# A change to a kernel

A Trainium2 kernel in Tile. Each change is traced through the code before it is run; then its result is given, and at the end why.

## The inputs

From the reference program:

~~~python
D_MODEL = 2048
BATCH = 1
SEQ = 256
DEPTH = 2
SGU_CHUNK = 128
SGU_GROUPS = 8
SGU_HEAD = 128
SGU_WIDTH = SGU_GROUPS * SGU_HEAD
MLA_HEADS = 8
MLA_Q_RANK = 512
MLA_KV_RANK = 512
MLA_NOPE = 128
MLA_ROPE = 64
MLA_V = 128
ROPE_THETA = 10000.0
ATTN_BLOCK = 128
HYB_IN = 2 * SGU_WIDTH + MLA_Q_RANK + MLA_KV_RANK + MLA_ROPE
HYB_MIX = SGU_WIDTH + MLA_HEADS * MLA_V
SSM_INNER = 2 * D_MODEL
SSM_HEAD_DIM = 64
SSM_HEADS = SSM_INNER // SSM_HEAD_DIM
SSM_GROUPS = 8
SSM_STATE = 128
SSM_CONV = 5
SSM_CHUNK = 256
SSM_CONV_CH = SSM_INNER + 2 * SSM_GROUPS * SSM_STATE
SSM_IN = SSM_INNER + SSM_CONV_CH + 2 * SSM_HEADS
FFN_HIDDEN = 4 * D_MODEL
N_EVEN = (DEPTH + 1) // 2
N_ODD = DEPTH // 2
EPS = 1e-6
kernel_name = 'hybrid_gmlp_mla_mamba2_adaln_encoder'
_first_inputs = setup_inputs
~~~

The reference program's inputs, by name, type and shape:

~~~text
x: float32 [1, 256, 2048]
c: float32 [1, 2048]
positions: int32 [1, 256]
ada_w: float32 [2, 2048, 12288]
ada_b: float32 [2, 12288]
norm_mix_g: float32 [2, 2048]
norm_ffn_g: float32 [2, 2048]
ffn_w1: float32 [2, 2048, 8192]
ffn_w2: float32 [2, 8192, 2048]
hyb_w_in: float32 [1, 2048, 3136]
sgu_norm_g: float32 [1, 1024]
sgu_w: float32 [1, 8, 128, 128]
sgu_b: float32 [1, 8, 128]
mla_q_norm_g: float32 [1, 512]
mla_kv_norm_g: float32 [1, 512]
mla_w_uq: float32 [1, 512, 1536]
mla_w_ukv: float32 [1, 512, 2048]
hyb_w_out: float32 [1, 2048, 2048]
ssm_w_in: float32 [1, 2048, 10368]
ssm_conv_w: float32 [1, 5, 6144]
ssm_conv_b: float32 [1, 6144]
ssm_dt_bias: float32 [1, 2, 64]
ssm_a_log: float32 [1, 2, 64]
ssm_d: float32 [1, 64]
ssm_norm_g: float32 [1, 4096]
ssm_w_out: float32 [1, 4096, 2048]
final_norm_g: float32 [2048]
~~~

## The kernel

This version passes the check below. Parts that the changes do not touch are left out, as marked.

~~~python
import math
from contextlib import ExitStack
import concourse.bass as bass
import concourse.tile as tile
from concourse import mybir
from concourse._compat import with_exitstack
F32 = mybir.dt.float32
F32R = mybir.dt.float32r
I32 = mybir.dt.int32
AF = mybir.ActivationFunctionType
ALU = mybir.AluOpType
AX = mybir.AxisListType
P = 128
S = 256
D = 2048
HALF = D // 2
KT = D // P
EPS = 1e-6
HEADS = 8
SCALE = (128 + 64) ** -0.5
GELU_C = math.sqrt(2.0 / math.pi)
PC = {}
_o = 0
for _n, _w in (
    ("mix0", 16), ("mix1", 16), ("ffn0", 16), ("ffn1", 16), ("fin", 16),
    ("sgu", 8), ("qn", 4), ("kvn", 4), ("dtb", 1), ("alog", 1),
    ("cw", 240), ("cb", 48), ("d", 32), ("sn", 32), ("adab", 192),
):
    PC[_n] = (_o, _o + _w)
    _o += _w
NPRM = _o
CC = {"ident": (0, 128), "rot": (128, 256), "invf": (256, 257), "tf": (257, 769), "tb": (769, 1281)}
NCST = 1281
SH1, SC1, G1, SH2, SC2, G2 = range(6)
ON_PE = (0, G1)
BY_TILE = ((0, SC1), (0, SH1), *((l, j) for l in range(2) for j in (SC2, SH2, G2)))
@with_exitstack
def tile_trunk(
# ... lines 39 to 47 left out
    bs: bass.AP,
    ada: bass.AP,
    w_st: bass.AP,
    w_hyb: bass.AP,
# ... lines 52 to 56 left out
):
    nc = tc.nc
    keep = ctx.enter_context(tc.tile_pool(name="keep", bufs=1))
    acts = {"A": ctx.enter_context(tc.tile_pool(name="actA", bufs=16))}
    wp = ctx.enter_context(tc.tile_pool(name="wp", bufs=3))
    ev = ctx.enter_context(tc.tile_pool(name="ev", bufs=9))
    pso = ctx.enter_context(tc.tile_pool(name="pso", bufs=4, space=bass.MemoryType.PSUM))
    ps1 = ctx.enter_context(tc.tile_pool(name="ps1", bufs=1, space=bass.MemoryType.PSUM))
    psm = ctx.enter_context(tc.tile_pool(name="psm", bufs=3, space=bass.MemoryType.PSUM))
    dram = ctx.enter_context(tc.tile_pool(name="dram", bufs=1, space=bass.MemoryType.DRAM))
    def sc(dt=F32):
        return ev.tile([P, S], dt, name="s")
    def bank():
        return psm.tile([P, 2 * S], F32, name="m")
    def pair():
        return acts["B"].tile([P, 2, S], F32, name="B")
    def flat(a):
        return a.rearrange("p a t -> p (a t)")
    cT = keep.tile([P, KT], F32, name="cT")
    nc.sync.dma_start(cT, cT_d)
    cst = keep.tile([P, 257], F32, name="cst")
# ... lines 78 to 81 left out
    x = keep.tile([P, KT, S], F32, name="x")
    for i in range(4):
        nc.sync.dma_start(x[:, 4 * i:4 * i + 4, :], xT[:, 4 * i:4 * i + 4, :])
    prm = keep.tile([P, NPRM], F32, name="prm")
    nc.sync.dma_start(prm, prm_d)
    for l, j in BY_TILE:
        if j in (SC1, SC2):
            v = prm[:, PC["adab"][0] + (l * 6 + j) * KT:PC["adab"][0] + (l * 6 + j + 1) * KT]
            nc.vector.tensor_scalar(v, v, 1.0, None, op0=ALU.add)
    def pr(name, i=None, n=1):
        a, b = PC[name]
        return prm[:, a:b] if i is None else prm[:, a + i:a + i + n]
    avg = {}
    for n in (D, 512):
        avg[n] = keep.tile([P, P], F32, name=f"avg{n}")
        nc.vector.memset(avg[n], 1.0 / n)
    epsc = keep.tile([P, 2], F32, name="epsc")
# ... lines 99 to 101 left out
    nc.scalar.activation(condT := keep.tile([P, KT], F32, name="condT"), cT, AF.Tanh, scale=0.5)
    nc.vector.scalar_tensor_tensor(condT, condT, 1.0, cT, op0=ALU.add, op1=ALU.mult)
    nc.vector.tensor_scalar(condT, condT, 0.5, None, op0=ALU.mult)
    def spread_cond(pool):
        cond = pool.tile([P, D], F32, name="cond")
        nc.gpsimd.dma_start(cond, cr_d[0].partition_broadcast(P))
        for i in range(4):
            v = cond[:, i * 512:(i + 1) * 512]
            pc = bank()
            nc.scalar.activation(pc, v, AF.Tanh, scale=0.5)
            nc.vector.scalar_tensor_tensor(v, pc, 1.0, v, op0=ALU.add, op1=ALU.mult)
        return cond
# ... lines 114 to 118 left out
    def more(*pools):
        for name, r in rings.items():
            r[1:] = [(wp, 3)] + [(pool, n[name]) for pool, n in pools if n.get(name)]
        stream["look"] = sum(n for _, n in rings["whi"][1:]) - 1
    def slot(name, width, dt=F32):
        i, pools = rings[name][0], rings[name][1:]
        rings[name][0] += 1
        i %= sum(n for _, n in pools)
        for pool, n in pools:
            if i < n:
                return pool.tile([P, width], dt, name=name, bufs=n)
            i -= n
    more()
    def load(src):
        raw = slot("raw", D)
        nc.sync.dma_start(raw, src)
        return raw
    def next_half():
# ... lines 137 to 147 left out
        if not st["cur"]:
            ada_units()
    def chunk():
        stream["used"] += 1
        return 2 * stream["used"] - 2
    def cut(w, a, n):
        st = stream
        i = w + a // HALF
        while len(st["halves"]) <= i + st["look"] and (st["cur"] or st["next"] < len(st["src"])):
            next_half()
        hi, lo = st["halves"][i]
        a %= HALF
        return hi[:, a:a + n], lo[:, a:a + n]
    def mm(o, w, s, act, first, last, clear=True):
        if o.shape[-1] == S:
            hi, lo = cut(w, s * P, P)
            for n, (a, b) in enumerate(((hi, 0), (hi, 1), (lo, 0))):
                nc.tensor.matmul(
                    o, a, act[:, b, :], start=clear and first and n == 0, stop=last and n == 2,
                    skip_group_check=True,
                )
            return
        mm_hi(o, w, s, act, first)
        mm_lo(o, w, s, act, last)
    def mm_hi(o, w, s, act, first):
        nc.tensor.matmul(o, cut(w, s * P, P)[0], flat(act), start=first, stop=False, skip_group_check=True)
    def mm_lo(o, w, s, act, last):
        nc.tensor.matmul(
            o[:, :S], cut(w, s * P, P)[1], act[:, 0, :], start=False, stop=last, skip_group_check=True
        )
    def acc_tile():
        return pso.tile([P, 2 * S], F32, name="o")
    def spare_bank():
        return ps1.tile([P, 2 * S], F32, name="p1")
# ... lines 182 to 197 left out
    def gemm4(hl, n=None, spare=True, feed=None, hook=None, single=False):
        os = [spare_bank() if spare and m == 0 else acc_tile() for m in range(4)]
        if single:
            os = [o[:, :S] for o in os]
# ... lines 202 to 220 left out
    def gemm16(hl, feed):
        banks = [spare_bank()] + [acc_tile() for _ in range(4)] + [bank() for _ in range(3)]
        os = [b[:, i * S:(i + 1) * S] for b in banks for i in range(2)]
        for k in range(KT):
            feed(k)
            w = chunk()
            for m in range(16):
                mm(os[m], w, m, hl[k], k == 0, k == KT - 1, m % 2 == 0)
        return os
    def total(o, bias=None, scale=None, out=None):
        if o.shape[-1] == S:
            r = sc() if out is None else out
            if bias is not None:
                nc.scalar.activation(r, o, AF.Identity, bias=bias)
            elif scale is not None:
                nc.scalar.activation(r, o, AF.Copy, scale=scale)
            else:
                nc.scalar.copy(r, o)
            return r
        b = sc()
        if bias is not None:
            nc.scalar.activation(b, o[:, S:], AF.Identity, bias=bias)
        elif scale is not None:
            nc.scalar.activation(b, o[:, S:], AF.Copy, scale=scale)
        else:
            nc.scalar.copy(b, o[:, S:])
        r = sc() if out is None else out
        if scale is not None:
            nc.vector.scalar_tensor_tensor(r, o[:, :S], scale, b, op0=ALU.mult, op1=ALU.add)
        else:
            nc.vector.tensor_tensor(r, o[:, :S], b, op=ALU.add)
        return r
    def split_into(hl, a):
        nc.scalar.copy(hl[:, 0, :], a)
        nc.vector.tensor_tensor(hl[:, 1, :], a, hl[:, 0, :].bitcast(F32), op=ALU.subtract)
        return hl
    def split(a, tag, pool=None):
        return split_into((pool or acts[tag]).tile([P, 2, S], F32R, name=tag), a)
    mod = {(l, j): keep.tile([P, KT], F32, name=f"mod{l}{j}") for l in range(2) for j in range(6)}
    state = {"todo": [], "rate": 0.0, "due": 0.0, "cond": None, "row": None, "pin": 0, "hold": None}
    def ada_unit(l, j, t):
        m = mod[l, j]
        raw = load(ada[(l * 6 + j) * KT + t])
        if (l, j) == ON_PE and t < KT // 2:
            if t == 0:
                state["row"] = spare_bank()
            for i in range(4):
                nc.tensor.matmul(
                    state["row"][32 * i:32 * i + 1, :], condT[:, 2 * t + i // 2:2 * t + i // 2 + 1], raw[:, i * 512:(i + 1) * 512],
                    start=t == 0, stop=t == KT // 2 - 1, skip_group_check=True,
                )
            if t == KT // 2 - 1:
                rows = state["rows"]()
                nc.gpsimd.memset(rows, 0.0)
                for i in range(4):
                    nc.scalar.copy(flat(rows)[32 * i:32 * i + 1, :], state["row"][32 * i:32 * i + 1, :])
                pt = bank()
                for i in range(4):
                    nc.tensor.transpose(pt[:, i * P:(i + 1) * P], flat(rows)[:, i * P:(i + 1) * P], ident)
                v = m[:, 0:KT // 2].rearrange("p (r b) -> p b r", b=4)
                pv = pt.rearrange("p (b d r q) -> p b d r q", b=4, d=2, q=32)
                for d, other in enumerate((pr("adab", (l * 6 + j) * KT, KT // 2).rearrange("p (r b) -> p b r", b=4), v)):
                    nc.vector.tensor_tensor(v, pv[:, :, d, :, 0], other, op=ALU.add)
            return
        if state["hold"] is None:
            ada_sum(l, j, t, raw)
        else:
            state["hold"].append((l, j, t, raw))
    def ada_sum(l, j, t, raw):
        m = mod[l, j]
        ins = nc.vector.scalar_tensor_tensor(
            raw, raw, 0.5, state["cond"], op0=ALU.mult, op1=ALU.mult, accum_out=m[:, t:t + 1]
        )
        if state["pin"]:
            state["pin"] -= 1
            tc.keep_in_program_order(ins)
        if t == KT - 1 and (l, j) not in BY_TILE:
            t0 = KT // 2 if (l, j) == ON_PE else 0
            nc.vector.tensor_tensor(m[:, t0:], m[:, t0:], pr("adab", (l * 6 + j) * KT + t0, KT - t0), op=ALU.add)
    def ada_queue(js, over, skip=0):
        state["todo"] += js
        state["rate"] = len(state["todo"]) / over
        state["due"] = -skip * state["rate"]
    def ada_units():
        state["due"] += state["rate"]
        while state["due"] >= 1.0 and state["todo"]:
            state["due"] -= 1.0
            ada_unit(*state["todo"].pop(0))
    def ada_held():
        held, state["hold"] = state["hold"] or [], None
        for u in held:
            ada_sum(*u)
    def ada_flush():
        while state["todo"]:
            ada_unit(*state["todo"].pop(0))
    def units(*js):
        return [(l, j, t) for l, j in js for t in range(KT)]
    def gains(l, name, j):
        g = keep.tile([P, KT], F32, name=f"gs{l}{name}")
        nc.vector.scalar_tensor_tensor(g, mod[l, j], 1.0, pr(name), op0=ALU.add, op1=ALU.mult)
        return g
    def sumsq(a, acc, first):
        if first:
            nc.scalar.activation(acc, a, AF.Square)
            return
        sq = sc()
        nc.scalar.activation(sq, a, AF.Square)
        nc.vector.tensor_tensor(acc, acc, sq, op=ALU.add)
    def tables():
        tc.keep_in_program_order(nc.scalar.preload_act_table_set("natural_log_exp_and_others"))
    def rsqrts(rs, vs, eps):
        for r, v in zip(rs, vs):
            nc.scalar.activation(r, v, AF.Ln, bias=eps)
        for r in rs:
            nc.scalar.activation(r, r, AF.Exp, scale=-0.5)
        for r, v in zip(rs, vs):
            t = sc()[:, :r.shape[-1]]
            nc.vector.scalar_tensor_tensor(t, v, eps, r, op0=ALU.add, op1=ALU.mult)
            nc.vector.scalar_tensor_tensor(t, t, -0.5, r, op0=ALU.mult, op1=ALU.mult)
            nc.vector.scalar_tensor_tensor(r, t, 1.5, r, op0=ALU.add, op1=ALU.mult)
    def colmean(parts, n):
        ms = bank()[:, :S]
        for i, a in enumerate(parts):
            nc.tensor.matmul(ms, avg[n], a, start=i == 0, stop=i == len(parts) - 1, skip_group_check=True)
        return ms
    def rms(parts, n):
        r = ev.tile([P, S], F32, name="rstd", bufs=1)
        rsqrts([r], [colmean(parts, n)], eps1)
        return r
    def xstats():
        return keep.tile([P, 2, S], F32, name="xacc", tag="xacc", bufs=1)
    def xstat(acc, t):
        if t == KT - 1:
            tc.keep_in_program_order(nc.vector.tensor_tensor(acc[:, 1, :], x[:, t, :], x[:, t, :], op=ALU.mult))
        else:
            sumsq(x[:, t, :], acc[:, 0, :], t == 0)
    def h_tile(t, r, gs, sh, fast=False):
        n = sc()
        nc.vector.tensor_tensor(n, x[:, t, :], r, op=ALU.mult)
        h = acts["A"].tile([P, 2, S], F32R, name="A")
        if fast:
            nc.scalar.activation(h[:, 0, :], n, AF.Identity, bias=sh, scale=gs)
            nc.vector.tensor_scalar(n, n, gs, sh, op0=ALU.mult, op1=ALU.add)
            nc.vector.tensor_tensor(h[:, 1, :], n, h[:, 0, :].bitcast(F32), op=ALU.subtract)
            return h
        nc.scalar.activation(n, n, AF.Identity, bias=sh, scale=gs)
        return split_into(h, n)
    def feeder(acc, cols):
        r = rms([acc[:, 0, :], acc[:, 1, :]], D)
        state["pin"] = 3
        hl = []
        def feed(k):
            if k == 1:
                ada_held()
            while len(hl) < min(k + 4, KT):
                t = len(hl)
                hl.append(h_tile(t, r, *cols(t), t < 2))
        return hl, feed
    def need(l, j, t):
        if (l, j, t) in state["todo"]:
            state["todo"].remove((l, j, t))
            ada_unit(l, j, t)
    def bias(l, j, t):
        i = (l * 6 + j) * KT + t
        return pr("adab")[:, i:i + 1]
    def by_tile(l, name, jc, jh, t):
        need(l, jc, t)
        need(l, jh, t)
        gs, sh = mod[l, jc][:, t:t + 1], mod[l, jh][:, t:t + 1]
        nc.vector.scalar_tensor_tensor(gs, gs, bias(l, jc, t), pr(name, t), op0=ALU.add, op1=ALU.mult)
        nc.vector.tensor_tensor(sh, sh, bias(l, jh, t), op=ALU.add)
        return gs, sh
    def columns(gs, sh):
        return lambda t: (gs[:, t:t + 1], sh[:, t:t + 1])
    def add_x(t, o, g):
        for i in range(o.shape[-1] // S):
            nc.vector.scalar_tensor_tensor(
                x[:, t, :], o[:, i * S:(i + 1) * S], g[:, t:t + 1], x[:, t, :], op0=ALU.mult, op1=ALU.add
            )
    def ffn(l, hl, feed, acc, rest, over, then=None, extra=(), done=lambda: None):
        g2 = mod[l, G2]
        with ExitStack() as es:
            fp = es.enter_context(tc.tile_pool(name="fp", bufs=1))
            b2 = None
            more(*extra, (fp, dict(raw=1, whi=1, wlo=1)))
            for half in range(2):
                hid = []
                def f1(o):
                    t = total(o)
                    nc.vector.scalar_tensor_tensor(t, t, 0.0, t, op0=ALU.max, op1=ALU.mult)
                    hid.append(split(t, "B") if len(hid) < 16 else split(t, "B2", b2))
                os = []
                if half == 0:
# ... lines 414 to 416 left out
                    b2 = es.enter_context(tc.tile_pool(name="b2", reuse_waits="tile", bufs=16))
                    ada_queue(units((l, G2)) + rest, over)
                for o in os:
                    f1(o)
                for m in range(len(os), 32):
                    f1(gemm(hl))
                for m in range(KT):
                    if half == 0:
                        need(l, G2, m)
                        nc.vector.tensor_tensor(g2[:, m:m + 1], g2[:, m:m + 1], bias(l, G2, m), op=ALU.add)
                    if half == 1 and m == KT - 1:
                        tables()
                        more()
                    add_x(m, gemm(hid, half == 1 and m == KT - 1), g2)
                    if half == 1:
                        xstat(acc, m)
                        if then is not None:
                            then(m)
    def rotary(cos, sin, pi_):
# ... lines 436 to 441 left out
        nc.vector.tensor_scalar(k, k, magic, None, op0=ALU.subtract)
        rest, e = 2.0 * math.pi, 5
        for i in range(4):
            part = math.floor(rest * 2.0 ** e) / 2.0 ** e if i < 3 else rest
            nc.vector.scalar_tensor_tensor(ang, k, -part, ang, op0=ALU.mult, op1=ALU.add)
            rest -= part
            e += 8
        lim = 3.1415925
# ... lines 450 to 456 left out
    def start(cos, sin, first, pool):
        with tc.tile_pool(name="sp", reuse_waits="tile", bufs=1) as sp:
            more((pool, dict(raw=3)), (sp, dict(raw=4)))
            pairs = []
            for i in range(8):
                sq = sp.tile([P, 2, S], F32, name="sq", bufs=3) if i else sp.tile([P, 2, S], F32, name="sq0")
                nc.scalar.activation(sq, x[:, 2 * i:2 * i + 2, :], AF.Square)
                pairs.append(sq)
                if i:
                    nc.vector.tensor_tensor(pairs[0], pairs[0], sq, op=ALU.add)
            r = rms([pairs[0][:, 0, :], pairs[0][:, 1, :]], D)
            hl, h32 = [], []
            def feed(k):
                while len(hl) < min(k + 2, KT):
                    t = len(hl)
                    gs, sh = by_tile(0, "mix0", SC1, SH1, t)
                    n = sp.tile([P, S], F32, name="h32", bufs=4)
                    nc.vector.tensor_tensor(n, x[:, t, :], r, op=ALU.mult)
                    nc.scalar.activation(n, n, AF.Identity, bias=sh, scale=gs)
                    h32.append(n)
                    hl.append(split(n, "A"))
            pi_ = sp.tile([P, S], I32, name="pi", bufs=1)
            nc.gpsimd.dma_start(pi_, pos[0].partition_broadcast(P))
            ov = [[bank(), bank()], [bank(), spare_bank()]]
            oq = [o[:, i * S:(i + 1) * S] for o in [acc_tile() for _ in range(4)] for i in range(2)]
            for kt in range(KT):
                feed(kt)
                if kt == 4:
                    rotary(cos, sin, pi_)
                if kt == KT - 2:
                    state["todo"] = first
                    for _ in range(3):
                        ada_unit(*state["todo"].pop(0))
                w = load(w_st[kt])
                for ch in range(2):
                    for tt in range(2):
                        nc.tensor.matmul(
                            ov[tt][ch], h32[kt][:, tt * P:(tt + 1) * P], w[:, ch * 512:(ch + 1) * 512],
                            start=kt == 0, stop=kt == KT - 1, skip_group_check=True,
                        )
                if kt == KT - 1:
                    more((pool, dict(raw=3)))
                    for _ in range(3):
                        next_half()
                for m in range(8):
                    nc.tensor.matmul(
                        oq[m], w[:, (8 + m) * P:(9 + m) * P], h32[kt],
                        start=kt == 0 and m % 2 == 0, stop=kt == KT - 1, skip_group_check=True,
                    )
        return hl, ov, oq
    def hybrid(acc, pool):
        cos = pool.tile([P, S], F32, name="cos")
        sin = pool.tile([P, S], F32, name="sin")
        gate = units((0, G1))
        rest = [(0, j, t) for t in range(KT) for j in (SC2, SH2)]
        gate = [gate[i // 2 + 8 * (i % 2)] for i in range(16)]
        first, rest = rest[:3], rest[3:]
        while gate:
            first += gate[:2] + rest[:1]
            gate, rest = gate[2:], rest[1:]
        first += rest
        state["todo"] = units((0, SC1), (0, SH1))
        hl, ov, oq = start(cos, sin, first, pool)
        acts["B"] = ctx.enter_context(tc.tile_pool(name="actB", reuse_waits="tile", bufs=16))
        state["rate"] = 1.0
        with ExitStack() as es:
            hp = es.enter_context(tc.tile_pool(name="hp", reuse_waits="tile", bufs=1))
            ht = es.enter_context(tc.tile_pool(name="ht", reuse_waits="tile", bufs=2))
            g1 = mod[0, G1]
            def t512():
                return ht.tile([P, 2, S], F32, name="t512", bufs=3)
            state["rows"] = t512
            accq = hp.tile([P, S], F32, name="accq")
            acck = hp.tile([P, S], F32, name="acck")
            def latent(o, t, a, name):
                r = o
                sumsq(r, a, t == 0)
                hlt = acts["B"].tile([P, 2, S], F32R, name="B")
                g = pr(name, t)
                nc.scalar.activation(hlt[:, 0, :], r, AF.Copy, scale=g)
                nc.vector.scalar_tensor_tensor(
                    hlt[:, 1, :], r, g, hlt[:, 0, :].bitcast(F32), op0=ALU.mult, op1=ALU.subtract
                )
                return hlt
            qlat = [latent(oq[t], t, accq, "qn") for t in range(4)]
            klat = [latent(oq[4 + t], t, acck, "kvn") for t in range(4)]
            wst = [flat(pair()) for _ in range(2)]
            bst = [flat(pair()) for _ in range(2)]
            for i in range(2):
                nc.gpsimd.dma_start(wst[i], wsT[:, i * 512:(i + 1) * 512])
                nc.gpsimd.dma_start(bst[i], bs[i * 512:(i + 1) * 512].partition_broadcast(P))
            vg = [[flat(pair()) for _ in range(2)] for _ in range(2)]
            for tt in range(2):
                for ch in range(2):
                    nc.scalar.copy(vg[tt][ch], ov[tt][ch])
            def rope(dst, q):
                rq = bank()[:, :S]
                nc.tensor.matmul(rq, rot, q, start=True, stop=True)
                t = sc()
                nc.vector.tensor_tensor(t, rq, sin, op=ALU.mult)
                nc.vector.tensor_tensor(dst, q, cos, op=ALU.mult)
                nc.vector.tensor_tensor(dst, dst, t, op=ALU.add)
            def gelu2(dst, src, n):
                a = sc() if n == S else flat(t512())
                nc.scalar.activation(a, src, AF.Square, scale=math.sqrt(0.044715))
                nc.vector.scalar_tensor_tensor(a, a, 1.0, src, op0=ALU.add, op1=ALU.mult)
                nc.scalar.activation(a, a, AF.Tanh, scale=GELU_C)
                nc.vector.scalar_tensor_tensor(dst, a, 1.0, src, op0=ALU.add, op1=ALU.mult)
            mv = hp.tile([P, 2, 2], F32, name="mv")
            rv = hp.tile([P, 2], F32, name="rv")
            sts = [hp.tile([P, 2, 6], F32, name=f"st{tt}") for tt in range(2)]
            def v_gelu(tt, ch):
                gelu2(vg[tt][ch], vg[tt][ch], 512)
                nc.vector.bn_stats(sts[tt][:, ch, :], vg[tt][ch])
                if ch == 1:
                    nc.vector.bn_aggr(mv[:, tt, :], sts[tt])
            rq, rk = accq, acck
            rkc = hp.tile([P, 2], F32, name="rkc")
            def norms():
                pm = bank()
                nc.tensor.matmul(pm[:, 0:S], avg[512], accq, start=True, stop=True)
                nc.tensor.matmul(pm[:, S:], avg[512], acck, start=True, stop=True)
                pk = bank()
                for tt in range(2):
                    nc.tensor.matmul(
                        pk[:, tt:tt + 1], acck[:, tt * P:(tt + 1) * P], avg[512][:, 0:1], start=True, stop=True
                    )
                rsqrts([rq, rk, rkc], [pm[:, 0:S], pm[:, S:], pk[:, 0:2]], eps1)
                rsqrts([rv], [mv[:, :, 1]], epsc[:, 1:2])
            def v_norm(tt, ch):
                nc.vector.tensor_scalar(
                    vg[tt][ch], vg[tt][ch], mv[:, tt, 0:1], rv[:, tt:tt + 1], op0=ALU.subtract, op1=ALU.mult
                )
            ug = []
            for g in range(8):
# ... lines 592 to 596 left out
                t = hp.tile([P, S], F32, name=f"u{g}")
# ... lines 598 to 604 left out
            kAB = hp.tile([P, 2, S], F32, name="kAB")
# ... lines 606 to 610 left out
            def half_a():
                if not slots:
                    t = acts["A"].tile([P, 2, S], F32, name="A")
                    slots.extend([t[:, 0, :], t[:, 1, :]])
                return slots.pop(0)
            def low_rank(lat):
                w = chunk()
                for i in range(4):
                    o = acc_tile()
                    o = o[:, :S]
                    for kt in range(4):
                        hi, lo = cut(w, (i * 4 + kt) * P, P)
                        for n, (a, b) in enumerate(((hi, 0), (hi, 1), (lo, 0))):
                            nc.tensor.matmul(
                                o, a, lat[kt][:, b, :], start=kt == 0 and n == 0, stop=kt == 3 and n == 2,
                                skip_group_check=True,
                            )
                    yield o
            mixed = []
            def gate_tile(g):
# ... lines 631 to 637 left out
                nc.vector.scalar_tensor_tensor(
                    t.rearrange("p (a i) -> p a i", a=2), pm.rearrange("p (a i) -> p a i", a=2), pr("sgu", g),
                    bst[g // 4][:, s][:, None, :].to_broadcast([P, 2, P]), op0=ALU.mult, op1=ALU.add,
                )
                nc.vector.scalar_tensor_tensor(ug[g], t, 0.5, ug[g], op0=ALU.mult, op1=ALU.mult)
            state["rate"] = 0.4
            for j in range(3):
                for i, o in enumerate(low_rank(qlat)):
                    m = 4 * j + i
                    q = half_a()
                    if m < 8:
                        nc.vector.tensor_tensor(q, o, rq, op=ALU.mult)
                        qn.append(q)
                    else:
                        r = sc()
                        nc.vector.tensor_tensor(r, o, rq, op=ALU.mult)
                        rope(q, r)
                        qr.append(q)
            for j in range(2):
                for i, o in enumerate(low_rank(klat)):
                    q = half_a()
                    nc.vector.tensor_tensor(q, o, rk, op=ALU.mult)
# ... lines 660 to 662 left out
            for ch in range(2):
                w = chunk()
                ov = [acc_tile(), acc_tile()]
                for kt in range(4):
                    hi, lo = cut(w, kt * 512, 512)
                    for tt in range(2):
                        s = slice(tt * P, (tt + 1) * P)
                        for n, (a, b) in enumerate(((0, hi), (0, lo), (1, hi))):
                            nc.tensor.matmul(
                                ov[tt], klat[kt][:, a, s], b,
                                start=kt == 0 and n == 0, stop=kt == 3 and n == 2, skip_group_check=True,
                            )
                for tt in range(2):
                    va[tt, ch] = flat(acts["A"].tile([P, 2, S], F32, name="A"))
                    nc.scalar.activation(va[tt, ch], ov[tt], AF.Copy, scale=rkc[:, tt:tt + 1])
            mixed += [split(t, "B") for t in ug]
            def head_scores(h):
                s = bank()
                sv = s.rearrange("p (a t) -> p a t", a=2)
                for qt in range(2):
                    c = slice(qt * P, (qt + 1) * P)
                    nc.tensor.matmul(sv[:, qt, :], qn[h][:, c], kn[h], start=True, stop=False, skip_group_check=True)
                    nc.tensor.matmul(
                        sv[:, qt, :], qr[h // 2][:, c], kAB[:, h % 2, :], start=False, stop=True, skip_group_check=True
                    )
                mx = ht.tile([P, 2], F32, name="mx")
                nc.vector.tensor_reduce(mx, sv, axis=AX.X, op=ALU.max)
                nc.vector.tensor_scalar(mx, mx, -SCALE, None, op0=ALU.mult)
                p = t512()
                sm = ht.tile([P, 2], F32, name="sm")
                for qt in range(2):
                    nc.scalar.activation(
                        p[:, qt, :], sv[:, qt, :], AF.Exp, bias=mx[:, qt:qt + 1], scale=SCALE, accum_out=sm[:, qt:qt + 1]
                    )
                nc.vector.reciprocal(sm, sm)
                for qt in range(2):
                    nc.scalar.activation(p[:, qt, :], p[:, qt, :], AF.Copy, scale=sm[:, qt:qt + 1])
                return p
            def head_out(h, p):
                pt = bank().rearrange("p (a t) -> p a t", a=2)
                for qt in range(2):
                    for kt in range(2):
                        nc.tensor.transpose(pt[:, kt, qt * P:(qt + 1) * P], p[:, qt, kt * P:(kt + 1) * P], ident)
                ps = t512()
                nc.scalar.copy(ps, pt)
                o = bank()[:, :S]
                for kt in range(2):
                    nc.tensor.matmul(
                        o, va[kt, h // 4][:, (h % 4) * P:(h % 4 + 1) * P], ps[:, kt, :], start=kt == 0, stop=kt == 1
                    )
                mixed.append(split(o, "B"))
            ps = {}
            state["rate"] = 1.0
            for h in range(HEADS + 1):
                if h < HEADS:
                    ps[h] = head_scores(h)
                    ada_units()
                if h > 0:
                    head_out(h - 1, ps.pop(h - 1))
            state["rate"] = 0.75
            os = gemm4(mixed, spare=False, single=True)
            for m in range(KT):
                if m == KT - 1:
                    tables()
                if m == 13:
                    state["hold"] = []
                add_x(m, os[m] if m < 4 else gemm(mixed, True), g1)
                xstat(acc, m)
    def mamba(hl, feed):
        y2 = [None] * 32
        with ExitStack() as es:
            mp = es.enter_context(tc.tile_pool(name="mp", reuse_waits="tile", bufs=1))
            mt = es.enter_context(tc.tile_pool(name="mt", reuse_waits="tile", bufs=2))
            more((mp, dict(whi=1, wlo=1)))
            tri = [pair() for _ in range(2)]
            for d in range(2):
                nc.gpsimd.dma_start(flat(tri[d]), cst_d[:, 257 + d * 512:769 + d * 512])
            hcw = mp.tile([P, 240], F32, name="hcw")
            nc.scalar.mul(hcw, pr("cw"), 0.5)
            hcb = mp.tile([P, 48], F32, name="hcb")
            nc.scalar.mul(hcb, pr("cb"), 0.5)
            xps = [mp.tile([P, S + 4], F32, name=f"xp{i}") for i in range(3)]
            for xp in xps:
                nc.gpsimd.memset(xp, 0.0)
            cnt = [0]
            def conv_silu(o, ch, dst):
                xp = xps[cnt[0] % 3]
                cnt[0] += 1
                total(o, out=xp[:, 2:2 + S])
                v = sc()
                nc.scalar.activation(
                    v, xp[:, 0:S], AF.Identity, bias=hcb[:, ch:ch + 1], scale=hcw[:, ch * 5:ch * 5 + 1]
                )
                for i in range(1, 5):
# ... lines 757 to 762 left out
            cumD = dram.tile([P, S], F32, name="cumD")
            dtT = mp.tile([P, 2, P], F32, name="dtT")
            cumT = mp.tile([P, 2, P], F32, name="cumT")
            def decay(o):
                dx = total(o, bias=pr("dtb"))
                e, s, s2, q = sc(), sc(), sc(), sc()
                both = pair()
# ... lines 770 to 781 left out
                ea = mt.tile([P, 1], F32, name="ea", bufs=1)
                nc.scalar.activation(ea, pr("alog"), AF.Exp)
                nc.vector.tensor_scalar(dA, dt, ea, -1.0, op0=ALU.mult, op1=ALU.mult)
                return dt, dA
            def sums(dt, dA):
                pt = bank()
                for i, src in enumerate((dt, dA)):
                    for tt in range(2):
                        nc.tensor.transpose(
# ... lines 791 to 807 left out
            def turn(cum):
                pn = bank()
                for tt in range(2):
                    nc.tensor.transpose(pn[:, tt * P:(tt + 1) * P], cum[:, tt * P:(tt + 1) * P], ident)
                nc.scalar.copy(flat(cumT), pn[:, :S])
            later = []
            step = [0]
            def after(n, fn, *a):
                later.append((step[0] + n, fn, a))
            def tick(n):
                step[0] = n
                due = [t for t in later if t[0] <= n]
                later[:] = [t for t in later if t[0] > n]
                for _, fn, a in due:
                    fn(*a)
            ysqs = []
            class Group:
                def __init__(self, g):
                    self.g = g
                    self.xs = [None] * 4
                    self.zt = [None] * 4
                    self.ws = {}
                    self.cu = [None] * 4
                    n = 10 * g
                    plan = [(3, self.products)] + [(5 + t, self.x_tokens, t) for t in range(4)]
                    plan += [(9 + t, self.y_tile, t) for t in range(4)]
                    plan += [(i if g else max(i, 5), self.weights, k // 2, k % 2) for k, i in enumerate((5, 6, 7, 8, 9, 10, 10, 11))]
                    plan += [(i, self.load_cu, t) for t, i in enumerate((3, 4, 7, 9))]
                    later.extend((n + i, fn, a) for i, fn, *a in plan)
                def load_cu(self, t):
                    h0 = self.g * 8 + t * 2
                    self.cu[t] = mt.tile([P, 2, 2, S], F32, name="cu", bufs=2)
                    nc.gpsimd.dma_start(
                        self.cu[t], cumD.rearrange("(d h) t -> d h t", d=2)[:, h0:h0 + 2, :].partition_broadcast(P)
                    )
                def b_tile(self, o):
                    self.bT = mt.tile([P, S], F32, name="bT", bufs=1)
                    conv_silu(o, 32 + self.g, self.bT)
                def c_tile(self, o):
                    self.cT = mt.tile([P, S], F32, name="cT", bufs=1)
                    conv_silu(o, 40 + self.g, self.cT)
                def products(self):
# ... lines 850 to 854 left out
                    cb = self.cb = mt.tile([P, 2, 384], F32, name="cb", bufs=1)
                    nc.scalar.copy(cb[:, 0, 0:256], pc[:, 0:256])
                    nc.scalar.copy(cb[:, 1, 128:384], pc[:, 256:512])
                    def side(dst, src, sign):
                        nc.gpsimd.affine_select(
                            dst, src, pattern=[[sign, P]], compare_op=ALU.is_ge, fill=0.0, base=0,
                            channel_multiplier=-sign,
                        )
# ... lines 863 to 866 left out
                def x_tile(self, t, o):
                    xt = self.xs[t] = mt.tile([P, S], F32, name="xs", bufs=4)
                    conv_silu(o, self.g * 4 + t, xt)
                def x_tokens(self, t):
                    if t == 0:
                        self.xT = mt.tile([P, 2, 512], F32, name="xT", bufs=1)
                    px = bank()
                    for tt in range(2):
                        nc.tensor.transpose(px[:, tt * P:(tt + 1) * P], self.xs[t][:, tt * P:(tt + 1) * P], ident)
                    nc.scalar.copy(
                        self.xT[:, :, t * P:(t + 1) * P], px[:, :S].rearrange("p (a q) -> p a q", a=2)
                    )
                def weights(self, t, hh):
                    h = self.g * 8 + t * 2 + hh
                    w = self.ws[t, hh] = mt.tile([P, 2, 384], F32, name="ww", bufs=4)
                    for tt in range(2):
                        fi = slice(0, 256) if tt == 0 else slice(128, 256)
                        bi = slice(0, 128) if tt == 0 else slice(0, 256)
                        nf = fi.stop - fi.start
                        nc.scalar.activation(
# ... lines 887 to 892 left out
                    nc.scalar.activation(w, w, AF.Exp, scale=-1.0)
                    for tt, cut_ in enumerate((256, 128)):
                        for d, (c0, c1) in enumerate(((0, cut_), (cut_, 384))):
                            nc.vector.scalar_tensor_tensor(
                                w[:, tt, c0:c1], w[:, tt, c0:c1], dtT[:, tt, d * 64 + h:d * 64 + h + 1],
                                self.cb[:, tt, c0:c1], op0=ALU.mult, op1=ALU.mult,
                            )
                    nc.vector.tensor_tensor(w[:, :, 0:P], w[:, :, 0:P], w[:, :, 256:384], op=ALU.add)
                def z_tile(self, t, o):
                    z = total(o, scale=0.5)
                    zt = self.zt[t] = mt.tile([P, S], F32, name="zt", bufs=3)
                    nc.scalar.activation(zt, z, AF.Tanh)
                    nc.vector.scalar_tensor_tensor(zt, zt, 1.0, z, op0=ALU.add, op1=ALU.mult)
                def y_tile(self, t):
                    j = self.g * 4 + t
                    py = spare_bank()
                    for n, (tt, i0, i1, w0) in enumerate(((0, 0, 256, 0), (1, 128, 256, 0), (1, 0, 128, 128))):
                        for hh in range(2):
                            c0 = t * P + hh * 64
                            nc.tensor.matmul(
                                py[hh * 64:(hh + 1) * 64, i0:i1], self.xT[:, tt, c0:c0 + 64],
                                self.ws[t, hh][:, tt, w0:w0 + i1 - i0], start=n == 0, stop=n == 2, skip_group_check=True,
                            )
# ... lines 916 to 918 left out
                    nc.vector.scalar_tensor_tensor(
                        y, self.xs[t], pr("d", j), py[:, :S], op0=ALU.mult, op1=ALU.add
                    )
                    nc.vector.tensor_tensor(y, y, self.zt[t], op=ALU.mult)
                    if t == 0:
                        ysqs.append(mt.tile([P, S], F32, name="ysq", bufs=4))
# ... lines 925 to 930 left out
                def norms(g0):
                    m = bank()
                    ms = [m[:, n * S:(n + 1) * S] for n in range(2)]
                    for n in range(2):
                        nc.tensor.matmul(ms[n], avg[512], ysqs[g0 + n], start=True, stop=True)
                    rsqrts(ysqs[g0:g0 + 2], ms, eps1)
                @staticmethod
                def scale_y(j):
                    nc.vector.scalar_tensor_tensor(
                        y2[j], y2[j], pr("sn", j), ysqs[j // 4], op0=ALU.mult, op1=ALU.mult
                    )
            os = gemm4(hl, KT, feed=feed, single=True)
            dt, dA = decay(os[0])
            for g in range(8):
                gr = Group(g)
                tiles_ = [gr.b_tile, gr.c_tile] + [lambda o, t=t: gr.x_tile(t, o) for t in range(4)]
                tiles_ += [lambda o, t=t: gr.z_tile(t, o) for t in range(4)]
                for i, fn in enumerate(tiles_):
                    if g == 7 and i == 8:
                        more()
                    o = os[1 + i] if g == 0 and i < 3 else gemm(hl, True)
                    if g == 0 and i == 2:
                        cum = sums(dt, dA)
                    if g == 0 and i == 5:
                        turn(cum)
                    if g > 0 or i >= 4:
# ... lines 957 to 962 left out
            Group.norms(6)
        def rest(k):
            j = 16 + k
            if j < 32:
                if j >= 24:
                    Group.scale_y(j)
                ya.append(split(y2[j], "B") if j < 31 else split_into(last, y2[j]))
        return ya, rest
    def mamba_out(ya, rest, acc, pool):
        with tc.tile_pool(name="op", reuse_waits="tile", bufs=1) as op:
            def hook(k):
                rest(k)
                if k == 6:
                    more((op, dict(raw=2)))
            os = gemm4(ya, 32, hook=hook)
            for m in range(KT):
# ... lines 979 to 981 left out
                if m == KT - 1:
                    tables()
                    more()
                add_x(m, os[m] if m < 4 else gemm(ya, m == KT - 1), mod[1, G1])
                xstat(acc, m)
            ada_flush()
    acc = xstats()
    last = keep.tile([P, 2, S], F32R, name="last")
    with tc.tile_pool(name="c1", bufs=1, side="right") as c1:
        state["cond"] = spread_cond(c1)
        cx_stack = ExitStack()
        cx = cx_stack.enter_context(tc.tile_pool(name="cx", bufs=1, reuse_waits="tile", side="right"))
# ... lines 994 to 996 left out
        acc = xstats()
        ffn(0, hl, feed, acc, units((1, SC1), (1, SH1), (1, G1), (1, SC2)), 108, extra=((cx, dict(raw=3)),), done=cx_stack.close)
        ada_flush()
    hl, feed = feeder(acc, columns(gains(1, "mix1", SC1), mod[1, SH1]))
    acc = xstats()
    ya, rest = mamba(hl, feed)
    c2 = ctx.enter_context(tc.tile_pool(name="c2", reuse_waits="tile", bufs=1))
    mamba_out(ya, rest, acc, c2)
    hl, feed = feeder(acc, lambda t: by_tile(1, "ffn1", SC2, SH2, t))
    acc = xstats()
    ffn(1, hl, feed, acc, [], 30, lambda m: nc.scalar.activation(x[:, m, :], x[:, m, :], AF.Copy, scale=pr("fin", m)))
    r = rms([acc[:, 0, :], acc[:, 1, :]], D)
    for i, j in ((0, 1), (1, 4), (4, 8), (8, 12), (12, 16)):
# ... lines 1010 to 1012 left out
_ORDER = ["xT", "cT", "cr", "pos", "prm", "cst", "wsT", "bs", "ada", "w_st", "w_hyb", "w_f1", "w_f2", "w_ssm", "w_so"]
def _layout(inp):
    import numpy as np
    f32 = np.float32
    inp = {k: np.asarray(v) for k, v in inp.items()}
    def cols(v):
        return np.asarray(v).reshape(-1, P).T
    def tiles(w):
        k, n = w.shape
        return w.reshape(k // P, P, n // P, P).transpose(2, 1, 0, 3)
    def first4(w):
        t = tiles(w[:, :512])
        t = t.reshape(4, P, -1, 4, P)
        return t.transpose(2, 1, 3, 0, 4).reshape(-1, P, KT * P)
    def first16(w):
        return w[:, :D].reshape(-1, P, D)
    def wide(w):
        k = w.shape[0]
        return w.reshape(k // 512, 4, P, 512).transpose(0, 2, 1, 3).reshape(k // 512, P, D)
    def deep(w):
        t = tiles(w)
        n = t.shape[0]
        return t.reshape(n, P, 2, KT * P).transpose(0, 2, 1, 3).reshape(2 * n, P, KT * P)
    flat = lambda t: t.reshape(t.shape[0], P, -1)
    a = {}
    a["xT"] = inp["x"][0].T.reshape(KT, P, S).transpose(1, 0, 2)
    a["cT"] = cols(inp["c"])
    a["cr"] = inp["c"]
    a["pos"] = inp["positions"]
    wc = inp["ssm_conv_w"][0]
    parts = [
        cols(inp["norm_mix_g"][0]), cols(inp["norm_mix_g"][1]), cols(inp["norm_ffn_g"][0]), cols(inp["norm_ffn_g"][1]),
        cols(inp["final_norm_g"]), cols(inp["sgu_norm_g"][0]), cols(inp["mla_q_norm_g"][0]), cols(inp["mla_kv_norm_g"][0]),
        cols(inp["ssm_dt_bias"][0].reshape(-1)), cols(inp["ssm_a_log"][0].reshape(-1)),
        wc.T.reshape(48, P, 5).transpose(1, 0, 2).reshape(P, 240), cols(inp["ssm_conv_b"][0]),
        cols(np.repeat(inp["ssm_d"][0], 64)), cols(inp["ssm_norm_g"][0]), cols(inp["ada_b"].reshape(-1)),
    ]
    a["prm"] = np.concatenate(parts, axis=1)
    rot = np.zeros((P, P), f32)
    for m in range(P):
        if m % 64 < 32:
            rot[m + 32, m] = -1.0
        else:
            rot[m - 32, m] = 1.0
    half = 32
    invf = (10000.0 ** (-np.arange(half) / half)).astype(f32)
    i = np.arange(S)
    tf = np.concatenate([(np.arange(P)[:, None] + P * t <= i[None, :]) for t in range(2)], axis=1).astype(f32)
    tb = np.concatenate([(np.arange(P)[:, None] + P * t >= i[None, :]) for t in range(2)], axis=1).astype(f32)
    a["cst"] = np.concatenate([np.eye(P, dtype=f32), rot, np.tile(invf, 4)[:, None], tf, tb], axis=1)
    a["wsT"] = inp["sgu_w"][0].transpose(2, 0, 1).reshape(P, 8 * P)
    a["bs"] = inp["sgu_b"][0].reshape(-1)
    ada = inp["ada_w"].transpose(0, 2, 1).reshape(192, P, D).copy()
    l, j = ON_PE
    ada[(l * 6 + j) * KT:(l * 6 + j) * KT + KT // 2] = (
        inp["ada_w"][l][:, j * D:j * D + D // 2].reshape(KT // 2, 2, P, D // 2).transpose(0, 2, 1, 3).reshape(KT // 2, P, D)
    )
    a["ada"] = ada
    w = inp["hyb_w_in"][0]
    u, v, q, kv, kp = np.split(w, [1024, 2048, 2560, 3072], axis=1)
    uq = inp["mla_w_uq"][0].reshape(512, HEADS, 192)
    uq = np.concatenate([uq[:, :, :128].reshape(512, -1), uq[:, :, 128:].reshape(512, -1)], axis=1)
    ukv = inp["mla_w_ukv"][0].reshape(512, HEADS, 256)
    def small(wm):
        t = tiles(wm)
        return t.reshape(t.shape[0] // 4, 4, P, 4, P).transpose(0, 2, 1, 3, 4).reshape(-1, P, D)
    wo = inp["hyb_w_out"][0]
    uv = ukv[:, :, 128:].reshape(512, 1024)
    a["w_st"] = np.concatenate([v.reshape(KT, P, 1024), q.reshape(KT, P, 512), kv.reshape(KT, P, 512)], axis=2)
    a["w_hyb"] = np.concatenate([
        flat(tiles(u)), flat(tiles(np.concatenate([kp, kp], axis=1))),
        small(uq), small(ukv[:, :, :128].reshape(512, 1024)), wide(uv[:, :512]), wide(uv[:, 512:]),
        first4(wo), flat(tiles(wo[:, 512:])),
    ])
    a["w_f1"] = np.stack([
        np.concatenate([first16(w1), flat(tiles(w1[:, D:]))]) for w1 in inp["ffn_w1"]
    ])
    a["w_f2"] = np.stack([
        np.concatenate([deep(w2[i * 2 * D:(i + 1) * 2 * D]) for i in range(2)]) for w2 in inp["ffn_w2"]
    ])
    w = inp["ssm_w_in"][0]
    z, xs, bm, cm, dt = np.split(w, [4096, 8192, 9216, 10240], axis=1)
    order = []
    for g in range(8):
        order += [bm[:, g * P:(g + 1) * P], cm[:, g * P:(g + 1) * P], xs[:, g * 512:(g + 1) * 512], z[:, g * 512:(g + 1) * 512]]
    w = np.concatenate([dt] + order, axis=1)
    a["w_ssm"] = np.concatenate([first4(w), flat(tiles(w[:, 512:]))])
    wo = inp["ssm_w_out"][0]
    a["w_so"] = np.concatenate([first4(wo), deep(wo[:, 512:])])
    return a
def kernel(**inputs):
    import numpy as _np
    import concourse.bacc as _bacc
    from concourse.bass_utils import run_bass_kernel_spmd as _run
# ... lines 1107 to 1109 left out
    for name in _ORDER:
        a = _np.ascontiguousarray(laid[name])
        arrays[f"in_{name}_dram"] = a
        args.append(nc.dram_tensor(f"in_{name}_dram", a.shape, mybir.dt.from_np(a.dtype), kind="ExternalInput").ap())
    args.append(nc.dram_tensor("out_0_dram", (P, KT, S), F32, kind="ExternalOutput").ap())
# ... lines 1115 to 1117 left out
    got = r.results[0]["out_0_dram"]
    return _np.ascontiguousarray(_np.asarray(got).reshape(P, KT, S).transpose(2, 1, 0).reshape(S, D))[None]
~~~

## The check

Each version is built for the chip and then run in the instruction-level simulator with its race detector on. The run must end, and the outputs must be finite and agree with the reference within bounds. A version can fail by a data race, a semaphore race, a deadlock, NaN or inf, wrong values, a read of memory that it has not written, or a refusal by the build. The simulator fills memory that was never written with NaN and refuses most reads of bytes that still belong to an earlier tile. Tile gives a tile its slot at its first write; tiles of one tag take their slots in the order in which the code first writes them, while other ready work may be reordered; a deadlock over slots is found when the kernel is built.

## Change 1, to the kernel above

~~~diff
--- before.py
+++ after.py
@@ -261,7 +261,8 @@
     def ada_unit(l, j, t):
         m = mod[l, j]
         raw = load(ada[(l * 6 + j) * KT + t])
-        if (l, j) == ON_PE and t < KT // 2:
+        if (l, j) == ON_PE:
+            half, t = divmod(t, KT // 2)
             if t == 0:
                 state["row"] = spare_bank()
             for i in range(4):
@@ -277,9 +278,10 @@
                 pt = bank()
                 for i in range(4):
                     nc.tensor.transpose(pt[:, i * P:(i + 1) * P], flat(rows)[:, i * P:(i + 1) * P], ident)
-                v = m[:, 0:KT // 2].rearrange("p (r b) -> p b r", b=4)
+                t0 = half * (KT // 2)
+                v = m[:, t0:t0 + KT // 2].rearrange("p (r b) -> p b r", b=4)
                 pv = pt.rearrange("p (b d r q) -> p b d r q", b=4, d=2, q=32)
-                for d, other in enumerate((pr("adab", (l * 6 + j) * KT, KT // 2).rearrange("p (r b) -> p b r", b=4), v)):
+                for d, other in enumerate((pr("adab", (l * 6 + j) * KT + t0, KT // 2).rearrange("p (r b) -> p b r", b=4), v)):
                     nc.vector.tensor_tensor(v, pv[:, :, d, :, 0], other, op=ALU.add)
             return
         if state["hold"] is None:
@@ -295,8 +297,7 @@
             state["pin"] -= 1
             tc.keep_in_program_order(ins)
         if t == KT - 1 and (l, j) not in BY_TILE:
-            t0 = KT // 2 if (l, j) == ON_PE else 0
-            nc.vector.tensor_tensor(m[:, t0:], m[:, t0:], pr("adab", (l * 6 + j) * KT + t0, KT - t0), op=ALU.add)
+            nc.vector.tensor_tensor(m, m, pr("adab", (l * 6 + j) * KT, KT), op=ALU.add)
     def ada_queue(js, over, skip=0):
         state["todo"] += js
         state["rate"] = len(state["todo"]) / over
@@ -509,7 +510,7 @@
         sin = pool.tile([P, S], F32, name="sin")
         gate = units((0, G1))
         rest = [(0, j, t) for t in range(KT) for j in (SC2, SH2)]
-        gate = [gate[i // 2 + 8 * (i % 2)] for i in range(16)]
+        gate, late = gate[:8], gate[8:]
         first, rest = rest[:3], rest[3:]
         while gate:
             first += gate[:2] + rest[:1]
@@ -712,11 +713,13 @@
                     )
                 mixed.append(split(o, "B"))
             ps = {}
-            state["rate"] = 1.0
+            state["rate"] = 0.0
+            for t in range(KT // 2):
+                need(0, G1, t)
             for h in range(HEADS + 1):
                 if h < HEADS:
                     ps[h] = head_scores(h)
-                    ada_units()
+                    ada_unit(*late[h])
                 if h > 0:
                     head_out(h - 1, ps.pop(h - 1))
             state["rate"] = 0.75
@@ -1064,9 +1067,11 @@
     a["bs"] = inp["sgu_b"][0].reshape(-1)
     ada = inp["ada_w"].transpose(0, 2, 1).reshape(192, P, D).copy()
     l, j = ON_PE
-    ada[(l * 6 + j) * KT:(l * 6 + j) * KT + KT // 2] = (
-        inp["ada_w"][l][:, j * D:j * D + D // 2].reshape(KT // 2, 2, P, D // 2).transpose(0, 2, 1, 3).reshape(KT // 2, P, D)
-    )
+    for half in range(2):
+        a0, c0 = (l * 6 + j) * KT + half * (KT // 2), j * D + half * (D // 2)
+        ada[a0:a0 + KT // 2] = (
+            inp["ada_w"][l][:, c0:c0 + D // 2].reshape(KT // 2, 2, P, D // 2).transpose(0, 2, 1, 3).reshape(KT // 2, P, D)
+        )
     a["ada"] = ada
     w = inp["hyb_w_in"][0]
     u, v, q, kv, kp = np.split(w, [1024, 2048, 2560, 3072], axis=1)
~~~

### Trace

1. Hunks in order.
 - `ada_unit` guard: all 16 units of (0, G1) take the TensorE branch, with `half, t = divmod(t, KT // 2)`. It touches `state["row"]` (ps1 tag "p1", one buffer).
 - Row result: `v` becomes `m[:, t0:t0 + 8]` and the bias slice gains `t0`. It touches `rows` (ht tag "t512", 3 buffers), `pt` (psm, 3 buffers) and mod[0, G1].
 - `ada_sum`: the bias add covers the full `m`.
 - `hybrid`: `gate` keeps units 0..7, and `late` holds 8..15.
 - Head loop: rate 0.0, `need(0, G1, t)` for t 0..7, then `ada_unit(*late[h])`.
 - `_layout`: both halves of the G1 block of `ada` take the row layout.

2. Does the load still use the full index? `raw = load(ada[(l * 6 + j) * KT + t])` precedes the divmod, so unit (0, G1, 8) loads ada[2*16 + 8 = 40] and then has half 1, t 0. Unit 15 loads 47 and has t 7. The loads match.

3. Host data. For half 1, a0 = 40 and c0 = 4096 + 1024 = 5120. The slice [2048, 1024] reshapes to (8, 2, 128, 1024) and is transposed to [t][p][two][col]. Block t therefore holds input rows (2t + two)*128 + p. Column group i of 512 has two = i//2 and output half i%2. The matmul uses `condT[:, 2 * t + i // 2:...]`, which is that same input block for t = 0, 3 and 7. The reused name `half` was read earlier only for `invf`, computed above, so nothing is disturbed.

4. Return from rows to columns. Row 32*i holds i = 2d + r. After the transposes, pt[p, b*128 + 64d + 32r] is output column r*512 + b*128 + p. The `v` view "(r b) -> p b r" puts it in m[:, t0 + 4r + b]. For half 1 these are columns 8..15, with bias columns 40..47 of adab. The first add writes `v` from d=0 plus bias; the second adds d=1 to `v`. Each VectorE add has one PSUM input, which the Trainium skill's PSUM page allows. Scaling is also consistent: `condT` was multiplied by 0.5, as `ada_sum` does for `cond`.

5. Accumulation. Question: does the second pass add onto the first? At half 1, t = 0 gives `start=t == 0` on each of the four rows 0, 32, 64, 96. The PSUM page states that `first_mm` clears bits over bank × quadrants written, and each row has its own quadrant. The four starts cannot clear one another, and the second pass overwrites. t = 1..7 add.

6. Unit order. `first` begins with three rest units, then g0 g1 r, g2 g3 r, g4 g5 r, g6 g7 r, then the remaining 25 rest units. Popping preserves g0..g7. If some remain at the heads, `need` issues them in rising t, so t=7 is last. Then `late[0]`..`late[7]` run at h 0..7; h = 8 is excluded by `if h < HEADS`. So the second `spare_bank()` is called only after the first row's copies are emitted.

7. Could another user of "p1" fall inside a row's life? `start` takes one for ov[1][1]; it is read by `nc.scalar.copy(vg[tt][ch], ov[tt][ch])` before the first gate unit. Printed heads use `bank()`, and `gemm4(mixed, spare=False, single=True)` avoids it. Units emitted inside `cut` during u gemms and `low_rank` run beside `acc_tile()` outputs. `gemm` and `gate_tile` are partly left out, so their spare use cannot be read. However, the old order placed g7 at the 22nd entry after the first three, whereas the new one places it 11th: the first row is held over a shorter stretch of the same code. The second row lives only within the printed heads.

8. Slots at the last trip, h = 7. t512 first writes come in the order p6, ps5, p7, rows, ps6. When `rows` is due, p6 and p7 are live and ps5 has its last reader emitted (the head_out(5) matmul), so `rows` takes that slot. ps6 follows the transposes that read p6 and those that read `rows`; either gives a slot. No wait points forward.
 Banks: s7 is freed after its two Exp reads; the ada `pt` is freed after the two adds; head_out(6) takes `pt` and `o`. With three buffers each request has an earlier tile whose readers are already emitted.

9. The first `rows` may now fall in the ug or low-rank stretch. `state["rows"] = t512` is set before any gate unit: `start` directly runs only three rest units, and its next_half calls have rate 0.0. `gelu2` takes its t512 temporary and finishes with it in four lines, with no `cut` between, so no t512 tile is pinned there. `low_rank` likewise keeps `o` in pso, not psm, across its cuts; `norms` and `rope` hold banks without a `cut`. The unseen lines of `gate_tile` are not guessed at.

10. raw slots. A late unit's raw is read by four matmuls at once, without `state["hold"]`. Its slot comes from the ring in code order, and earlier occupants are weights split or units summed by emitted code. `look` is one less than the whi count, so lookahead splits wait only on matmuls already emitted. Hence no TensorE wait on a later TensorE instruction appears.

11. Does the shift of `todo` harm the held units? The hazard: a by-tile unit appended to `hold` at m = 13 but read in feed(0), before `ada_held()` at k == 1. feed(0) wants t 0..3, i.e. rest 0..7. Let p be pops before the heads after the first three, and q after. Formerly rest popped by m = 13 was about p + 8 + q minus 16 gates; now p + q minus 8 gates, the same number. Any gates taken by `need` only bring rest units forward. With w_hyb's sources, p is about 11 and q about 9, giving rest through index 14. That clears 7, so the early tiles are summed before the hold.

12. Does setting rate 0.0 drop work? No `cut` occurs in the heads, and rate becomes 0.75 before `gemm4`. `due` keeps its fraction. Units still queued at ffn0 go through `need` in `by_tile`.

13. `ada_sum` without t0: (0, G1) never reaches it. For (1, SC1), (1, SH1), (1, G1), t0 was 0 already, so the added range is identical. Every column of mod[0, G1] is written before `add_x`: columns 0..7 by unit 7, 8..15 by late[7], both emitted before `gemm4`.

14. Weighing. No fault follows from a step. The riskiest new access is the second row pass through the single "p1" buffer with its `rows` tile amid the heads; `state["row"] = spare_bank()` after the first pass's copies, and `start=t == 0`, close it. The forecast is a pass, with remaining doubt in the hidden lines of `gate_tile` and `gemm` and in slot order.

Verdict before the run: it passes the check (chance of passing: 86 in 100).

### Result

The version passed the check. It also gave the right result on a Trainium2 chip.

## Why change 1 passed

A near version read memory that it had not written, or went out of bounds:

~~~text
RuntimeError: Attempt to read data for sbuf tensor mod02_105 (id: 16) accessed memory that's uninitialized
~~~

From that version to this one:

~~~diff
--- before.py
+++ after.py
@@ -514,6 +514,6 @@
         first, rest = rest[:3], rest[3:]
         while gate:
-            first += gate[:1] + rest[:1]
-            gate, rest = gate[1:], rest[1:]
+            first += gate[:2] + rest[:1]
+            gate, rest = gate[2:], rest[1:]
         first += rest
         state["todo"] = units((0, SC1), (0, SH1))
@@ -715,4 +715,6 @@
             ps = {}
             state["rate"] = 0.0
+            for t in range(KT // 2):
+                need(0, G1, t)
             for h in range(HEADS + 1):
                 if h < HEADS:
~~~

The weak place is the split of the sixteen (0, G1) units into a queued half and a `late` half. Columns 0 to 7 of mod[0, G1] are written only when `t == KT // 2 - 1` in the first half, that is by unit 7. Nothing in `add_x(m, ..., g1)` calls `need` for G1.

The near version queued one gate per rest unit, which puts unit 7 at the 15th entry after the first three, and it had no `need` loop before the heads. With `state["rate"] = 0.0`, the head loop pops nothing from `todo`; it only runs `late`. Unit 7 could therefore still be queued when the residual add began. The message names `mod02_105`, which is mod[0, G1]; the reader is likely `add_x`, which the message does not name.

This version moves unit 7 to the 11th entry and, as a safeguard, runs `need(0, G1, t)` for t 0 to 7 before `late[0]`. That also finishes the first row before `state["row"] = spare_bank()` replaces it. `need` does nothing for a unit already popped, so the guarantee does not depend on the pop count, which rests on left-out `next_half`.

The deciding rule comes from the code and the message: a gate column must be written before `add_x` reads it. Which hunk alone would suffice is not run.

The trace in hindsight. Step 6 covers it: `need` issues any leftover first-half units in rising t before `late[0]`. Step 13 completes it by naming the writer of every G1 column before `add_x`. Recounted: entries 22 and 11 for unit 7, 25 remaining rest units, `ada` index 40 and c0 5120 all hold.

Step 14 ranks the second pass through "p1" as the riskiest access; the near run broke instead on a read of mod[0, G1] where it had not yet been written. Step 11 rests on a guess, p about 11 and q about 9, because `next_half` is left out. Steps 7, 9 and 10 also lean on left-out lines of `gemm`, `gate_tile` or `next_half`. The pass settles those doubts for this version only.

To carry over. When queued work that fills a tile is split into a rate-driven part and an explicitly issued part, find the line that forces the queued part to finish before the shared state is reused and before the first read. Do not rely on an estimated pop count.
